# A change to a kernel

A Trainium2 kernel in raw Bass. Each change is traced through the code before it is run; then its result is given, and at the end why.

## The inputs

From the reference program:

~~~python
D_MODEL = 1024
BATCH = 1
SEQ = 256
DEPTH = 2
GRID_W = 64
CTX_LEN = 256
MIX_WIDTH = D_MODEL
DA_WIDTH = MIX_WIDTH // 2
DA_HEADS = 4
DA_VDIM = DA_WIDTH // DA_HEADS
DA_HEAD_DIM = DA_VDIM // 2
SG_WIDTH = MIX_WIDTH - DA_WIDTH
SG_GROUPS = 4
SG_GROUP_DIM = SG_WIDTH // SG_GROUPS
CHUNK = 128
Q_BLOCK = 128
ROPE_BASE = 10000.0
D_FF = 2816
N_EXPERTS = 8
TOP_K = 2
D_EXPERT = 3584
N_DENSE = (DEPTH + 1) // 2
N_MOE = DEPTH // 2
EPS = 1e-6
IN_COLS = 3 * DA_WIDTH + 2 * SG_WIDTH
kernel_name = "hybrid_diffattn_sgu_moe_dit"
_drawn_inputs = setup_inputs
def setup_inputs(seed: int = 0) -> dict:
    key = jax.random.key(seed)
    ks = jax.random.split(key, 28)
    f32 = jnp.float32
    nrm = lambda k, shape, s: (jax.random.normal(k, shape, f32) * s)
    gain = lambda k, shape: 1.0 + 0.05 * jax.random.normal(k, shape, f32)
    D = D_MODEL
    return {
        "x": nrm(ks[0], (BATCH, SEQ, D), 1.0),
        "c": nrm(ks[1], (BATCH, D), 1.0),
        "ctx": nrm(ks[2], (BATCH, CTX_LEN, D), 1.0),
        "c_ctx": nrm(ks[3], (D,), 1.0),
        "ada_w": nrm(ks[4], (DEPTH, D, 6 * D), 0.5 * D ** -0.5),
        "ada_b": nrm(ks[5], (DEPTH, 6 * D), 0.02),
        "pre_mix_g": gain(ks[6], (DEPTH, D)),
        "post_mix_g": gain(ks[7], (DEPTH, D)),
        "pre_ffn_g": gain(ks[8], (DEPTH, D)),
        "post_ffn_g": gain(ks[9], (DEPTH, D)),
        "w_in": nrm(ks[10], (DEPTH, D, IN_COLS), D ** -0.5),
        "w_out": nrm(ks[11], (DEPTH, MIX_WIDTH, D), MIX_WIDTH ** -0.5),
        "lam_q1": nrm(ks[12], (DEPTH, DA_HEAD_DIM), 0.1),
        "lam_k1": nrm(ks[13], (DEPTH, DA_HEAD_DIM), 0.1),
        "lam_q2": nrm(ks[14], (DEPTH, DA_HEAD_DIM), 0.1),
        "lam_k2": nrm(ks[15], (DEPTH, DA_HEAD_DIM), 0.1),
        "subln_g": gain(ks[16], (DEPTH, DA_VDIM)),
        "sg_ln_g": gain(ks[17], (DEPTH, SG_WIDTH)),
        "sg_ln_b": nrm(ks[18], (DEPTH, SG_WIDTH), 0.02),
        "sg_w": nrm(ks[19], (DEPTH, SG_GROUPS, CHUNK, CHUNK), CHUNK ** -0.5),
        "sg_b": 1.0 + nrm(ks[20], (DEPTH, SG_GROUPS, CHUNK), 0.02),
        "ffn_w1": nrm(ks[21], (N_DENSE, D, D_FF), D ** -0.5),
        "ffn_w3": nrm(ks[22], (N_DENSE, D, D_FF), D ** -0.5),
        "ffn_w2": nrm(ks[23], (N_DENSE, D_FF, D), D_FF ** -0.5),
        "router_w": nrm(ks[24], (N_MOE, D, N_EXPERTS), D ** -0.5),
        "moe_w1": nrm(ks[25], (N_MOE, N_EXPERTS, D, D_EXPERT), D ** -0.5),
        "moe_w3": nrm(ks[26], (N_MOE, N_EXPERTS, D, D_EXPERT), D ** -0.5),
        "moe_w2": nrm(ks[27], (N_MOE, N_EXPERTS, D_EXPERT, D), D_EXPERT ** -0.5),
    }
def setup_inputs(seed=0):
    import zlib
    import numpy as np
    out = dict(_drawn_inputs(seed))
    spreads = {}
    factors = {'lam_k2': 2.872, 'subln_g': 12.689, 'sg_ln_g': 3.564, 'sg_ln_b': 50.725, 'sg_b': 26.969}
    for name, (base, spread) in spreads.items():
        noise = np.random.default_rng([zlib.crc32(name.encode()), seed]).standard_normal(out[name].shape)
        drawn = base * np.exp(spread * noise) if base else spread * noise
        out[name] = __import__('jax').numpy.asarray(drawn.astype(out[name].dtype))
    for name, factor in factors.items():
        out[name] = (out[name] * factor).astype(out[name].dtype)
    return out
~~~

## The kernel

This version passes the check below. Parts that the changes do not touch are left out, as marked.

~~~python
from contextlib import ExitStack
import math
import numpy as np
import concourse.bass as bass
from concourse import mybir
F32 = mybir.dt.float32
F32R = mybir.dt.float32r
I32 = mybir.dt.int32
U32 = mybir.dt.uint32
ALU = mybir.AluOpType
ACT = mybir.ActivationFunctionType
AX = mybir.AxisListType
P = 128
D = 1024
KD = D // P
NB = 4
NLAT = 2
HEADS = 4
HD = 64
DA = 512
SG = 512
IN = 2560
FF = 2816
NE = 8
DE = 3584
EPS = 1e-6
SCALE = HD ** -0.5
UW = 1024
RAW = 8
RAW_E = 12
ADA_SEQ = [(0, 0, q) for q in range(4)] + [(0, p, h) for p in (3, 4) for h in range(2)]
ADA_AT = {2: 4, 4: 5, 6: 6, 7: 7}
QUARTERS = ((0,), (1, 2), (3,), ())
PARTS = [(0, 2), (1, 0), (1, 1), (0, 5), (1, 3), (1, 4), (1, 2), (1, 5)]
GATES = [i for i, (_, p) in enumerate(PARTS) if p in (2, 5)]
# ... lines 36 to 42 stand in the diff
CAT = (4, 5, 6, 7, 0, 1, 2, 3)
IN_ORDER = (0, 1, 2, 4, 3)
ORDER = {0: (2, 3, 0, 1), 1: (0, 1)}
NORM_AT = {0: 9, 1: 5}
MIX_AT = {0: (10, 11, 13, 15), 1: (7, 8)}
GATE_AT = {0: (11, 12, 14, 16), 1: (8, 9)}
BANK_W, BANK_O, BANK_UG, BANK_MIX = 3, 2, 4, 5
BANK_ADA = BANK_MIX
SPL = 4
AHEAD = SPL - 1
ATS = 6
STEPS = DE // 512
UE = 12 * STEPS
CAP = NLAT * P
XIN_AT = 40
YOUT_AT = 20
C_ID, C_TRIU, C_ONES, C_IOTA, C_SELC, C_COS, C_SIN = 0, 128, 256, 384, 392, 394, 522
C_END = 650
def constants():
    c = np.zeros((P, C_END), np.float32)
    c[:, C_ID:C_ID + P] = np.eye(P)
    c[:, C_TRIU:C_TRIU + P] = np.triu(np.ones((P, P)))
    c[:, C_ONES:C_ONES + P] = 1
    c[:, C_IOTA:C_IOTA + NE] = np.arange(NE)
    for q in range(4):
        for r in range(2):
            c[32 * q + r, C_SELC + r] = 1
    half = HD // 2
    inv = (np.float32(10000.0) ** (-np.arange(0, half, 2, dtype=np.float32) / np.float32(half))).astype(np.float32)
    tok = np.arange(NLAT * P)
    row, col = (tok // HD).astype(np.float32), (tok % HD).astype(np.float32)
    ar, ac = row[:, None] * inv, col[:, None] * inv
    ang = np.concatenate([ar, ar, ac, ac], -1)
    sgn = np.concatenate([-np.ones(16), np.ones(16)] * 2).astype(np.float32)
    cos, sin = np.cos(ang).astype(np.float32), np.sin(ang).astype(np.float32) * sgn
    c[:, C_COS:C_COS + 128] = cos.reshape(NLAT, P, HD).transpose(1, 0, 2).reshape(P, 128)
    c[:, C_SIN:C_SIN + 128] = sin.reshape(NLAT, P, HD).transpose(1, 0, 2).reshape(P, 128)
    return c
def ada_slot(l, t):
    return ADA_AT.get(t) if l == 0 else None
def acc_row(i, r):
    return 1 if i == GATES[3] else min(r, streams(i) - 1)
def streams(i):
    return 2 if PARTS[i] in ((0, 2), (0, 5), (1, 0), (1, 1)) else 1
class Unit:
    def __init__(self, k, kind, n, src, shape):
        self.k, self.src, self.shape = k, src, shape
        self.split, self.acc = kind == "s", kind == "c"
        self.s = n if kind == "s" else None
        self.a = n if kind == "a" else None
        self.c = n if kind == "c" else None
def plan_units(ada_w, w_in, w_out, w1, w3, w2):
    units, at, step_end = [], {}, {}
    n = dict(s=0, a=0, c=0)
    def add(key, src, split, shape, kind=None):
        kind = kind or ("s" if split else "a")
        u = Unit(len(units), kind, n[kind], src, shape)
        n[kind] += 1
        units.append(u)
        at.setdefault(key, []).append(u)
    def acc(count):
        for _ in range(count):
            i, k = n["c"] // KD, n["c"] % KD
            l, p = PARTS[i]
            add(("acc", i), ada_w[l][P * k:P * (k + 1), D * p:D * (p + 1)].rearrange("(k p) n -> p k n", p=P), False, (1, UW), "c")
    def tall(w, k0, nk, c0, nc_):
        return w[k0 * P:(k0 + nk) * P, c0:c0 + nc_].rearrange("(k p) n -> p k n", p=P)
    def ada(n0, n1):
        for n in range(n0, n1):
            l, part, half = ADA_SEQ[n]
# ... lines 113 to 118 left out
    for l in range(2):
# ... lines 120 to 140 left out
        if l == 0:
            i = 0
            for g, (c0, gc) in enumerate(GROUPS):
                for c in range(c0, c0 + gc, 2):
                    for key, w in (("w1", w1), ("w3", w3)):
                        for h in range(2):
                            add((key, c), tall(w[0], 4 * h, 4, P * c, 2 * P), True, (4, 256))
                            acc(FFN_ACC.get(i, 0))
                            i += 1
                for n2 in range(2):
                    for c in range(c0, c0 + gc, 2):
                        add(("w2", g, n2), tall(w2[0], c, 2, 512 * n2, 512), True, (2, 512))
                        acc(FFN_ACC.get(i, 0))
# ... lines 154 to 156 left out
def program(nc, x, c, ctx, c_ctx, ada_w, ada_b, pre_mix_g, post_mix_g, pre_ffn_g, post_ffn_g, w_in, w_out,
# ... lines 158 to 162 left out
    with ExitStack() as stack:
# ... lines 164 to 181 left out
        X = end[0]
# ... lines 183 to 254 left out
        ps = stack.enter_context(nc.psum_tensor("ps", [P, 8, 512], F32))
# ... lines 256 to 263 left out
        dve_ch, act_ch = sem("dve_ch"), sem("act_ch")
        S = {}
# ... lines 266 to 295 left out
        first_units = {"mix0": at["in", 0, IN_ORDER[0]][0].s, "ffn0": at["w1", 0][0].s, "mix1": at["in", 1, IN_ORDER[0]][0].s}
# ... lines 297 to 321 left out
        def scores(l, t):
            first = 0 if t % 2 == 0 else 6
            return ps[:, first:first + 2, 0:512 if items[l][t][0] < NLAT else 256]
# ... lines 325 to 343 left out
        def _(sp):
# ... lines 345 to 372 left out
            def experts(turn):
# ... lines 374 to 384 left out
                def expert(e, first, last):
                    for i, (w, s, n) in enumerate(expert_units()):
                        if first and turn and i == 0:
                            take_x(0)
                        if i == XIN_AT and not last:
                            if first and not turn:
                                sp.wait_ge(sg("x sent"), 16 * 2 * NLAT)
                            take_x(e + 1)
                        if i == YOUT_AT and not first:
# ... lines 394 to 513 left out
        def _(pe):
# ... lines 515 to 567 left out
            def keep_warm(n, out):
                for i in range(n):
                    pe.matmul(out, ident, ident, start=True, stop=True)
            def turn_h(key, nb, ks=range(KD)):
                for b in range(nb):
                    if key == "ffn1":
                        keep_warm(12 if b else 6, ps[:, 7, P * b:P * b + P])
# ... lines 575 to 579 left out
            def turn_block(key, b):
                pe.wait_ge(sg("xn " + key), b + 1)
                if key == "mix1" and b >= 2:
                    pe.wait_ge(sg("hT32 mix1"), KD)
                for k in range(KD):
                    if key == "mix1" and b == 0 and k == 4:
# ... lines 586 to 589 left out
            def project_after_ffn():
                def part(jn, u, i, blocks):
                    h, lo = (view(t, u) for t in split_at(u.s))
                    for kk in range(2):
                        k = 2 * i + kk
                        for b in blocks:
                            if jn + b // 2 == 0 or (jn == 1 and b == 2):
                                pe.wait_ge(sg("hT mix1"), k + 1 if jn == 0 else KD + max(k + 1, 4))
# ... lines 598 to 600 left out
                turn_block("mix1", 0)
                turn_block("mix1", 1)
# ... lines 603 to 607 left out
                for i in range(2):
                    pe.wait_ge(lo_done, us[i].s + 1)
                    part(1, us[i], i, (0, 1))
                    if i == 0:
                        turn_block("mix1", 2)
                        turn_block("mix1", 3)
# ... lines 614 to 831 left out
                            acc_sum(FFN_SUM[12 * g + 2 * (c - c0)], 4)
                        for wi, key in enumerate(("w1", "w3")):
                            if c >= 2:
                                pe.wait_ge(sg(("silu", "gated up")[wi]), c)
                            for i, u in enumerate(at[key, c]):
                                pe.wait_ge(lo_done, u.s + 1)
                                h, lo = (view(t, u) for t in split_at(u.s))
                                for ci in range(2):
                                    for kk in range(4):
                                        k = 4 * i + kk
                                        if c + wi + ci == 0:
                                            pe.wait_ge(sg("hT ffn0"), KD + k + 1)
                                        m = mm3(ps[:, 2 * wi + ci, :], h[:, kk, P * ci:P * ci + P], lo[:, kk, P * ci:P * ci + P],
                                                hT_hi[:, k, :], hT_lo[:, k, :], k == 0, k == KD - 1)
                                m.then_inc(unit_used, 1)
                    for n2 in range(2):
                        us = at["w2", g, n2]
                        if n2 == 0 and 12 * g + 4 in FFN_SUM:
                            part = FFN_SUM[12 * g + 4]
                            if part in MODS:
                                pe.wait_ge(sg("silu"), c0 + gc)
                                acc_turn(part, 1)
                                pe.wait_ge(sg("arow"), len(ADA_SEQ) + MODS.index(part) + 1)
                            else:
                                pe.wait_ge(sg("gate row"), GATES.index(part) + 1)
                        if 12 * g + 2 * gc + n2 * len(us) in FFN_SUM:
                            pe.wait_ge(sg("silu"), c0 + gc)
                            acc_sum(FFN_SUM[12 * g + 2 * gc + n2 * len(us)], 0)
                        if n2 == 1 and 12 * g + 2 * gc in FFN_SUM:
                            acc_turn(FFN_SUM[12 * g + 2 * gc], 1)
                        def product(i, b):
                            h, lo = (view(t, us[i]) for t in split_at(us[i].s))
                            if i == 0 and 2 * g + n2 > 0:
                                pe.wait_ge(sg("y sum"), NB * (2 * g + n2 - 1) + b + 1)
                            for kk in range(2):
                                a = (c0 + 2 * i + kk) % ATS
                                m = mm3(ps[:, 4 + b, :], at_hi[:, a, P * b:P * b + P], at_lo[:, a, P * b:P * b + P],
                                        h[:, kk, :], lo[:, kk, :], i == 0 and kk == 0, i == len(us) - 1 and kk == 1)
                            if i == len(us) - 1 and b < NB - 1:
                                m.then_inc(sg("y part"), 1)
                            return m
                        if g == len(groups) - 1 and n2:
                            for b in range(NB):
                                for i, u in enumerate(us):
                                    if b == 0:
                                        pe.wait_ge(lo_done, u.s + 1)
                                    m = product(i, b)
                                    if b == NB - 1:
                                        m.then_inc(unit_used, 1)
                        else:
                            for i, u in enumerate(us):
                                pe.wait_ge(lo_done, u.s + 1)
                                pe.wait_ge(sg("AT"), c0 + 2 * i + 2)
                                for b in range(NB):
                                    m = product(i, b)
                                m.then_inc(unit_used, 1)
            def route():
                pe.wait_ge(sg("ws in"), 16 * 3)
                for k in range(KD):
                    pe.wait_ge(sg("hT32 ffn1"), k + 1)
                    m = pe.matmul(ps[0:NE, 0, 0:NLAT * P], rw[:, k, :], hT32_late[:, k, 0:NLAT * P], start=(k == 0), stop=(k == KD - 1))
                m.then_inc(sg("logits"), 1)
                for tb in range(NLAT):
                    if tb:
                        pe.wait_ge(sg("logits"), 2)
                        for half in range(NLAT):
                            m = pe.transpose(ps[:, half, 0:NE], by_expert[0:NE, half, :], ident[0:NE, 0:NE])
                        m.then_inc(sg("logits"), 1)
                    for k in range(KD):
                        m = pe.transpose(ps[:, 4 + 2 * tb + k // 4, P * (k % 4):P * (k % 4) + P], hT32_late[:, k, P * tb:P * tb + P], ident)
# ... lines 902 to 907 stand in the diff
                pe.matmul(ps[:, 2, 0:8], triu_r[:, :], mask_r[:, 0:8], start=True, stop=True).then_inc(sg("ranks"), 1)
# ... lines 909 to 914 stand in the diff
                    for tb in range(NLAT):
                        m = pe.matmul(ps[:, 4 + k // 4, P * (k % 4):P * (k % 4) + P], hrow[:, tb, P * k:P * k + P], perm[:, tb, :],
                                      start=(tb == 0), stop=(tb == NLAT - 1))
                    if k % 4 == 3:
                        m.then_inc(sg("gathered"), 1)
            def turn_last():
                pe.wait_ge(sg("flag set"), 1)
                pe.wait_ge(sg("perm"), 2 * NLAT)
                for tb in range(NLAT):
                    m = pe.transpose(ps[:, 6, P * tb:P * tb + P], perm_last[:, tb, :], ident)
                m.then_inc(sg("ranks"), 1)
            def last_rows():
                pe.wait_ge(sg("gap exp"), 2)
                for tb in range(NLAT):
                    for half in range(2):
                        if tb == 0 and half:
                            pe.wait_ge(sg("y copied"), NE)
                        pe.matmul(ps[:, 2 * tb + half, :], turned_last[:, tb, :], ysb[:, 512 * half:512 * half + 512],
                                  start=True, stop=True).then_inc(sg("last rows"), 1)
            def gather(count):
                pe.wait_ge(sg("xe in"), count)
                for k in range(KD):
                    m = pe.transpose(ps[:, 2 + k // 4, P * (k % 4):P * (k % 4) + P], xe[:, P * k:P * k + P], ident)
                    if k % 4 == 3:
                        m.then_inc(sg("gathered"), 1)
            def experts(turn):
                base = NS0 + turn * NE * UE
                if turn:
                    gather(16 * NE * turn)
                else:
                    gather_first()
                def expert(e, first, last):
                    def took(s):
                        return e * UE + (base + s + 1)
                    def up(s, w):
                        for n in range(4):
                            i = (end_w1, end_w3)[w](s) - 3 + n
                            pe.wait_ge(lo_done, took(i))
                            if s + w == 0 and n % 2 == 0:
                                pe.wait_ge(sg("he"), e * 2 + (2 * NE * turn + 1 + n // 2))
                            for kk in range(2):
                                k = 2 * n + kk
                                r = [t[:, (base + i) % SPL, 512 * kk:512 * kk + 512] for t in (w_hi, w_lo)]
                                m = mm3(ps[:, 2 * (s % 2) + w, :], he_hi[:, k, :], he_lo[:, k, :], *r, k == 0, k == KD - 1)
                            m.then_inc(unit_used, 1)
                    def turn_a(s):
                        pe.wait_ge(sg("ae32"), e * STEPS + (STEPS * NE * turn + s + 1))
                        for j in range(4):
                            m = pe.transpose(ps[:, 4 + s % 2, P * j:P * j + P], ae32[:, s % 2, P * j:P * j + P], ident)
                        m.then_inc(sg("ae ps"), 1)
                    def down(s):
                        pe.wait_ge(sg("ae"), e * STEPS + (STEPS * NE * turn + s + 1))
                        for n in range(4):
                            if s == STEPS - 2 and n == 3:
                                turn_a(STEPS - 1)
                            i = end_w2(s) - 3 + n
                            pe.wait_ge(lo_done, took(i))
                            for n2 in range(2):
                                r = [t[:, (base + i) % SPL, 512 * n2:512 * n2 + 512] for t in (w_hi, w_lo)]
                                m = mm3(ps[:, 6 + n2, :], ae_hi[:, s % 2, P * n:P * n + P], ae_lo[:, s % 2, P * n:P * n + P],
                                        *r, s == 0 and n == 0, s == STEPS - 1 and n == 3)
                            m.then_inc(unit_used, 1)
                    for s in range(STEPS):
                        up(s, 0)
                        if s:
                            turn_a(s - 1)
                        up(s, 1)
                        if s == 0 and first and turn == 0:
                            turn_last()
                        if s == 1 and not (first and turn == 0):
# ... lines 985 to 999 left out
            for l in range(2):
# ... lines 1001 to 1003 left out
                if l == 0:
                    turn_block("ffn0", 2)
                    keep_warm(12, pair_at("ffn0", 1, 0)[:, P:2 * P])
# ... lines 1007 to 1018 left out
        def _(act):
# ... lines 1020 to 1097 left out
            def norm_after_ffn():
                first = first_units["mix1"]
# ... lines 1100 to 1102 left out
                pre_square("mix1", 1, 0, 0)
                pre_root("mix1", 0)
                pre_square("mix1", 1, 0, 1)
                pre_root("mix1", 1)
                ffn_square(1, 2)
                split_upto(first + 1)
                modulate_pair("mix1", 1, 0, 0, range(2))
                ffn_square(1, 3)
                modulate_pair("mix1", 1, 0, 0, (2, 3))
                post_root_pair(1)
                split_upto(first + 2)
                modulate_pair("mix1", 1, 0, 0, (4, 5))
                split_upto(first + 3)
                modulate_pair("mix1", 1, 0, 0, (6, 7))
                pre_square("mix1", 1, 0, 2)
                split_upto(first + 4)
                pre_root("mix1", 2)
                pre_square("mix1", 1, 0, 3)
                pre_root("mix1", 3)
                split_upto(first + 5)
                modulate_pair("mix1", 1, 0, 1, range(4))
                split_upto(first + 6)
                modulate_pair("mix1", 1, 0, 1, range(4, KD))
# ... lines 1126 to 1286 left out
            def experts(turn):
# ... lines 1288 to 1293 left out
                def expert(e, first, last):
                    done = [AHEAD + 1 if first and turn == 0 else 0]
# ... lines 1296 to 1300 left out
                    if not first:
# ... lines 1302 to 1358 left out
        def _(dve):
# ... lines 1360 to 1473 left out
                    a = mod_a[:, l, w, ks, :]
                    link(dve.tensor_tensor(a, new, col(part * KD), ALU.add))
                    ins = dve.scalar_tensor_tensor(out=a, in0=a, scalar=1.0, in1=col(48 + KD * w), op0=ALU.add, op1=ALU.mult)
                ins.then_inc(sg("ada fin"), 1)
            def pre_mean(key, b):
                dve.wait_ge(sg("ss " + key), b + 1)
                dve.tensor_scalar(st[:, 4 + b:5 + b], st[:, b:b + 1], 1.0 / D, EPS, ALU.mult, ALU.add).then_inc(sg("ms " + key), 1)
            def pre_scale(key, b):
                dve.wait_ge(sg("rt " + key), b + 1)
                link(dve.reciprocal(st[:, 12 + b:13 + b], st[:, 8 + b:9 + b]))
                dve.tensor_scalar(xn[:, b, :], xs[:, b, :], st[:, 12 + b:13 + b], None, ALU.mult).then_inc(sg("xn " + key), 1)
            def prenorm(key, nb, update):
                for t in range(nb + 2):
                    if t < nb:
                        update(t)
                    if 1 <= t <= nb:
                        pre_mean(key, t - 1)
                    if t >= 2:
                        pre_scale(key, t - 2)
            def split_h(key, ks):
                for k in ks:
                    dve.wait_ge(sg("hT32 " + key), k + 1)
                    link(dve.tensor_copy(hT_hi[:, k, :], hT32(key)[:, k, :]))
                    dve.tensor_tensor(hT_lo[:, k, :], hT32(key)[:, k, :], hT_hi[:, k, :].bitcast(F32), ALU.subtract)\
                        .then_inc(sg("hT " + key), 1)
            def split_pair(key, p, ks):
                o = slice(256 * p, 256 * p + 256)
                for k in ks:
                    dve.wait_ge(sg("hT32 " + key), KD * p + k + 1)
                    link(dve.tensor_copy(hT_hi[:, k, o], hT32(key)[:, k, o]))
                    dve.tensor_tensor(hT_lo[:, k, o], hT32(key)[:, k, o], hT_hi[:, k, o].bitcast(F32), ALU.subtract)\
                        .then_inc(sg("hT " + key), 1)
            def post_gates(key, half, which, dst, srcs, blocks):
                layer, n = int(key[-1]), len(srcs)
                dve.wait_ge(sg("gates in"), gates_in[gate_for[key]])
                for b in blocks:
                    dve.wait_ge(sg("ss " + key), half * n + b + 1)
                    o = slice(512 * half, 512 * half + 512)
                    dve.tensor_tensor(dst[:, b, o], srcs[b], gg[:, gate_at(layer, which, b // NLAT), o], ALU.mult)\
                        .then_inc(sg("z " + key), 1)
            def ffn_gates(half, blocks):
                post_gates("pf0", half, 1, y0, [y0[:, b, 512 * half:512 * half + 512] for b in range(NB)], blocks)
            def post_mean_pair(p):
                o, q = slice(20 + 2 * p, 22 + 2 * p), slice(16 + 2 * p, 18 + 2 * p)
                dve.wait_ge(sg("ss pf0"), NB + 2 * p + 2)
                link(dve.tensor_tensor(st[:, o], st[:, q], st[:, o], ALU.add))
                dve.tensor_scalar(st[:, o], st[:, o], 1.0 / D, EPS, ALU.mult, ALU.add).then_inc(sg("ms pf0"), 1)
            def post_root_pair(p):
                dve.wait_ge(sg("rt pf0"), p + 1)
                link(dve.reciprocal(st[:, 28 + 2 * p:30 + 2 * p], st[:, 24 + 2 * p:26 + 2 * p]))
                dve.wait_ge(sg("z pf0 context" if p else "z pf0"), 4)
            def ffn_add(g, n2, b):
                y = y0[:, b, 512 * n2:512 * n2 + 512]
                if b < NB - 1:
                    dve.wait_ge(sg("y part"), (NB - 1) * (2 * g + n2) + b + 1)
                else:
                    dve.wait_ge(unit_used, last_s(("w2", g, n2)) + 1)
                if g == 0:
                    dve.tensor_copy(y, ps[:, 4 + b, :]).then_inc(sg("y sum"), 1)
                else:
                    dve.wait_ge(sg("y sum"), NB * (2 * (g - 1) + n2) + b + 1)
                    dve.tensor_tensor(y, y, ps[:, 4 + b, :], ALU.add).then_inc(sg("y sum"), 1)
            def norm_after_ffn():
                first = first_units["mix1"]
                update = residual(y0, "x ffn")
                post_root_pair(0)
                last = len(groups) - 1
                update(0)
                update(1)
                pre_mean("mix1", 0)
# ... lines 1544 to 1551 stand in the diff
                post_mean_pair(1)
                split_pair("mix1", 0, (2, 3))
                split_upto(first + 2)
                split_pair("mix1", 0, (4, 5))
                split_upto(first + 3)
                split_pair("mix1", 0, (6, 7))
                post_root_pair(1)
                update(2)
                update(3)
                split_upto(first + 4)
                pre_mean("mix1", 2)
                pre_scale("mix1", 2)
                pre_mean("mix1", 3)
                pre_scale("mix1", 3)
                split_upto(first + 5)
                split_pair("mix1", 1, range(4))
                split_upto(first + 6)
                split_pair("mix1", 1, range(4, KD))
            def residual(src, done):
                def update(b):
                    dve.scalar_tensor_tensor(out=xs[:, b, :], in0=src[:, b, :], scalar=st[:, 28 + b:29 + b], in1=xs[:, b, :],
                                             op0=ALU.mult, op1=ALU.add).then_inc(sg(done), 1)
                    if done != "final x":
                        dve.wait_ge(sg(done), b + 1)
                return update
            def rope(l, b, t):
                cos = cst[:, C_COS + HD * b:C_COS + HD * b + HD].unsqueeze(1).to_broadcast([P, 8, HD])
                sin = cst[:, C_SIN + HD * b:C_SIN + HD * b + HD].rearrange("p (r f i) -> p r f i", r=2, f=2)
                src, tmp, turned = proj[:, b, DA * t:DA * t + DA], rtmp[:, 0:DA], rtmp[:, DA:2 * DA]
                pair = src.rearrange("p (h r f i) -> p h r f i", r=2, f=2, i=16)
                tv = tmp.rearrange("p (h r f i) -> p h r f i", r=2, f=2, i=16)
                dve.tensor_tensor(turned.rearrange("p (h d) -> p h d", d=HD), src.rearrange("p (h d) -> p h d", d=HD), cos, ALU.mult)
                for f in range(2):
                    link(dve.tensor_tensor(tv[:, :, :, f, :], pair[:, :, :, 1 - f, :],
                                           sin[:, :, f, :].unsqueeze(1).to_broadcast([P, 8, 2, 16]), ALU.mult))
                dve.tensor_tensor(src, turned, tmp, ALU.add).then_inc(sg("rope"), 1)
                dve.wait_ge(sg("rope"), 2 * NLAT * l + NLAT * t + b + 1)
            def spatial_stats(l, b):
                link(dve.bn_stats(st2[:, 104:110], proj[:, b, 4 * DA:5 * DA]))
                link(dve.bn_aggr(st[:, 48 + 2 * b:50 + 2 * b], st2[:, 104:110]))
            def spatial_root(l, nb):
                dve.tensor_scalar(st[:, 40:40 + nb], st[:, 49:49 + 2 * nb:2], EPS, None, ALU.add).then_inc(sg("ln ms"), 1)
            def project_in(l):
                for jn, j in enumerate(IN_ORDER[:2]):
                    for n, u in enumerate(at["in", l, j]):
                        split_upto(u.s + AHEAD)
                        if jn == 1 and n >= NLAT:
                            dve.wait_ge(sg("proj%d" % l), proj_n[l][0])
                            rope(l, n - NLAT, 0)
                split_upto(at["in", l, IN_ORDER[2]][3].s)
                dve.wait_ge(sg("proj%d" % l), proj_n[l][1])
                for b in range(NLAT):
                    rope(l, b, 1)
                split_upto(at["in", l, IN_ORDER[3]][3].s)
                if l == 0:
                    lambdas()
            def gate(l, i):
                b = out_blocks(l)[i]
                dve.wait_ge(sg("mixed"), NB * l + i + 1)
                dve.wait_ge(sg("proj%d" % l), proj_n[l][3] + i + 1)
                for g in range(4):
                    u = proj[:, b, 3 * DA + P * g:3 * DA + P * g + P]
                    ins = dve.scalar_tensor_tensor(out=u, in0=ps[:, BANK_MIX, P * g:P * g + P], scalar=pcol[:, l, 64 + g:65 + g],
                                                   in1=u, op0=ALU.add, op1=ALU.mult)
                ins.then_inc(sg("gated"), 1)
            def attend(l):
                its = items[l]
                n = len(its)
                nb = len(out_blocks(l))
                for t in range(n + LAG + 1):
# ... lines 1622 to 1724 left out
                            ffn_add(g, n2, b)
                            if ends and n2:
                                ffn_gates(1, (b,))
                        if ends and n2:
                            post_mean_pair(0)
                        elif ends:
                            ffn_gates(0, (0, 1))
            def route():
                lg, mx, idf = rs[:, 0:16], rs[:, 16:32], rs[:, 32:48]
                oh = rs[:, 48:80].rearrange("p (j t e) -> p j t e", j=2, t=NLAT)
                first_slot = rs[:, 96:112]
                dve.tensor_copy(triu_r[:, :], triu)
                dve.tensor_copy(ones_r[:, :], ones).then_inc(sg("route consts"), 1)
                link(dve.tensor_scalar(first_slot.rearrange("p (t e) -> p t e", e=NE), iota[:, 0:NE].unsqueeze(1).to_broadcast([P, NLAT, NE]),
                                       float(CAP), -1.0, ALU.mult, ALU.add))
                dve.wait_ge(sg("logits"), 1)
                dve.tensor_copy(by_expert[0:NE, :, :], ps[0:NE, 0, 0:NLAT * P].rearrange("e (t n) -> e t n", t=NLAT)).then_inc(sg("logits"), 1)
                dve.wait_ge(sg("logits"), 3)
                link(dve.tensor_copy(lg.rearrange("p (t e) -> p t e", e=NE), ps[:, 0:NLAT, 0:NE]))
                for tb in range(NLAT):
                    o = slice(8 * tb, 8 * tb + 8)
                    link(dve.max(mx[:, o], lg[:, o]))
                    link(dve.max_index(idx[:, tb, :], mx[:, o], lg[:, o]))
                link(dve.tensor_copy(idf, idx[:, :, :].rearrange("p t e -> p (t e)")))
                for tb in range(NLAT):
                    for j in range(2):
                        link(dve.tensor_scalar(oh[:, j, tb, :], iota[:, 0:8], idf[:, 8 * tb + j:8 * tb + j + 1], None, ALU.is_equal))
                    dve.tensor_tensor(rs[:, 80 + tb:81 + tb], mx[:, 8 * tb + 1:8 * tb + 2], mx[:, 8 * tb:8 * tb + 1], ALU.subtract)\
                        .then_inc(sg("gap"), 1)
                dve.tensor_tensor(mask_r[:, :], rs[:, 48:64], rs[:, 64:80], ALU.add).then_inc(sg("mask"), 1)
                dve.wait_ge(sg("ranks"), 1)
                rank0 = rs[:, 32:34]
                link(dve.tensor_tensor(rank0, ps[:, 2, 0:2 * NE:NE], mask_r[:, 0:2 * NE:NE].bitcast(F32), ALU.mult))
                for tb in range(NLAT):
                    dve.tensor_scalar(perm[:, tb, :], ps[:, 2, P:2 * P], rank0[:, tb:tb + 1], None, ALU.is_equal).then_inc(sg("perm"), 1)
                slot = rs[:, 112:128]
                link(dve.tensor_tensor(slot, ps[:, 2, 0:16], first_slot, ALU.add))
                chosen = rs[:, 0:32]
                link(dve.tensor_tensor(chosen.rearrange("p (j n) -> p j n", j=2), rs[:, 48:80].rearrange("p (j n) -> p j n", j=2),
                                       slot.unsqueeze(1).to_broadcast([P, 2, 16]), ALU.mult))
                link(dve.tensor_reduce(rs[:, 92:96], chosen.rearrange("p (n e) -> p n e", e=NE), AX.X, ALU.add))
                dve.tensor_copy(dest[:, :], rs[:, 92:96]).then_inc(sg("dest"), 1)
                dve.wait_ge(sg("ranks"), 2)
                link(dve.tensor_reduce(rs[:, 90:91], ps[:, 3, 0:8], AX.X, ALU.max))
                dve.tensor_copy(flag[:, :], rs[:, 90:91]).then_inc(sg("flag set"), 1)
                dve.wait_ge(sg("flag set"), 1)
            def token_gates():
                rank_last = rs[:, 34:36]
                link(dve.tensor_tensor(rank_last, ps[:, 2, NE - 1:2 * NE:NE], mask_r[:, NE - 1:2 * NE:NE].bitcast(F32), ALU.mult))
                for tb in range(NLAT):
                    dve.tensor_scalar(perm_last[:, tb, :], ps[:, 2, P:2 * P], rank_last[:, tb:tb + 1], None, ALU.is_equal)
                dve.wait_ge(sg("gap exp"), 1)
                link(dve.tensor_scalar(rs[:, 84:86], rs[:, 82:84], 1.0, None, ALU.add))
                link(dve.reciprocal(rs[:, 86:88], rs[:, 84:86]))
                link(dve.tensor_tensor(rs[:, 88:90], rs[:, 86:88], rs[:, 82:84], ALU.mult))
                once, part, others, last = rs[:, 36:37], rs[:, 0:4], rs[:, 4:8], rs[:, 8:10]
                link(dve.tensor_scalar(once, rs[:, 90:91], P + 0.5, None, ALU.is_le))
                link(dve.scalar_tensor_tensor(out=part, in0=rs[:, 48 + NE - 1:80:NE], scalar=once, in1=rs[:, 86:90], op0=ALU.mult, op1=ALU.mult))
                link(dve.tensor_tensor(last, part[:, 0:2], part[:, 2:4], ALU.add))
                for tb in range(NLAT):
                    dve.tensor_scalar(perm_last[:, tb, :], perm_last[:, tb, :], last[:, tb:tb + 1], None, ALU.mult).then_inc(sg("perm"), 1)
                link(dve.tensor_tensor(others, rs[:, 86:90], part, ALU.subtract))
            def split_he(n, bank=2):
                for half in range(2):
                    dve.wait_ge(sg("he hi"), n + (half + 1))
                    he = he_hi[:, 4 * half:4 * half + 4, :].bitcast(F32)
                    dve.tensor_tensor(he_lo[:, 4 * half:4 * half + 4, :], ps[:, bank + half, :].rearrange("p (k t) -> p k t", t=P), he,
                                      ALU.subtract).then_inc(sg("he"), 1)
            def experts(turn):
                base = turn * NE * UE
# ... lines 1795 to 1801 stand in the diff
                        for i in range(done[0], min(i1, UE - 1) + 1):
                            split_lo(NS0 + base + i, expert_raw(i), e * UE + (NS0 + base + i + 1))
                        done[0] = max(done[0], i1 + 1)
                    split_to(AHEAD)
                    def lo_a(s):
                        dve.wait_ge(sg("ae hi"), e * STEPS + (STEPS * NE * turn + s + 1))
                        dve.tensor_tensor(ae_lo[:, s % 2, :], ps[:, 4 + s % 2, :], ae_hi[:, s % 2, :].bitcast(F32), ALU.subtract)\
# ... lines 1809 to 1814 stand in the diff
                        dve.wait_ge(sg("silu e"), e * STEPS + (STEPS * NE * turn + s + 1))
                        dve.wait_ge(unit_used, e * UE + (NS0 + base + end_w3(s) + 1))
                        dve.tensor_tensor(ae32[:, s % 2, :], sge[:, s % 2, :], ps[:, 2 * (s % 2) + 1, :], ALU.mult)\
                            .then_inc(sg("ae32"), 1)
                        if s == 0 and first and turn == 0:
                            dve.wait_ge(sg("ranks"), 3)
                            dve.tensor_copy(turned_last[:, :, :], ps[:, 6, 0:NLAT * P].rearrange("p (t n) -> p t n", t=NLAT))
                        if s:
                            split_to(end_w2(s - 1) + AHEAD - (s == STEPS - 1))
                    lo_a(STEPS - 1)
                    split_to(UE - 1)
                    if not last:
                        split_he(e * 2 + (2 * NE * turn + 2))
                expert(0, True, False)
                if turn == 0:
                    busiest.append(dve.value_load(flag[0:1, 0:1], min_val=0, max_val=NLAT * P))
                with dve.Fori(1, NE - 1) as e:
                    expert(e, False, False)
                expert(NE - 1, False, True)
            prenorm("mix0", NB, lambda b: None)
            for c in range(4):
                ada_copy(c, ADA)
                ada_finish(c, ADA)
                if c == 0:
                    take(at["in", 0, IN_ORDER[0]][c].k + 1)
                split_h("mix0", (2 * c, 2 * c + 1))
                if c:
                    take(at["in", 0, IN_ORDER[0]][c].k + 1)
            for l in range(2):
                nb = len(out_blocks(l))
                project_in(l)
                attend(l)
                split_cat(l, nb, range(4, KD))
                split_upto(last_s(("out", l, 1)))
                key = "pm%d" % l
                post_gates(key, 0, 0, zmix, [ps[:, 2 * b, :] for b in out_blocks(l)], out_blocks(l))
                for b in out_blocks(l):
                    dve.wait_ge(sg("ss " + key), nb + b + 1)
                    link(dve.tensor_tensor(st[:, 20 + b:21 + b], st[:, 16 + b:17 + b], st[:, 20 + b:21 + b], ALU.add))
                    dve.tensor_scalar(st[:, 20 + b:21 + b], st[:, 20 + b:21 + b], 1.0 / D, EPS, ALU.mult, ALU.add)\
                        .then_inc(sg("ms " + key), 1)
                    dve.tensor_tensor(zmix[:, b, 512:1024], ps[:, 2 * b + 1, :], gg[:, gate_at(l, 0, b // NLAT), 512:1024], ALU.mult)\
                        .then_inc(sg("z " + key), 1)
                    dve.wait_ge(sg("rt " + key), b + 1)
                    link(dve.reciprocal(st[:, 28 + b:29 + b], st[:, 24 + b:25 + b]))
                    dve.wait_ge(sg("z " + key), nb + b + 1)
                    if l == 0:
                        dve.wait_ge(s_x, 16 * 2 * NB)
                    residual(zmix, "x mix%d" % l)(b)
                    if l == 0 and b >= 2:
                        split_pair("ffn0", 0, (0, 1) if b == 2 else (4, 5))
                    pre_mean("ffn%d" % l, b)
                    if l == 0 and b == 2:
                        split_pair("ffn0", 0, (2,))
                    pre_scale("ffn%d" % l, b)
                    if l == 0 and b == 2:
                        split_upto(first_units["ffn0"])
                        split_pair("ffn0", 0, (3,))
                if l == 0:
                    split_pair("ffn0", 0, (6, 7))
                    for k in range(KD):
                        split_pair("ffn0", 1, (k,))
                        if k in (3, 5, 7):
                            split_upto(first_units["ffn0"] + k // 2)
                    ffn()
                    norm_after_ffn()
            for i in range(2):
                split_lo(NS0 + i, expert_raw(i), NS0 + i + 1)
            route()
            split_lo(NS0 + 2, expert_raw(2), NS0 + 3)
# ... lines 1885 to 1947 left out
~~~

## The check

Each version is built for the chip and then run in the instruction-level simulator with its race detector on. The run must end, and the outputs must be finite and agree with the reference within bounds. A version can fail by a data race, a semaphore race, a deadlock, NaN or inf, wrong values, a read of memory that it has not written, or a refusal by the build. The simulator fills memory that was never written with NaN and refuses most reads of bytes that still belong to an earlier tile.

## Change 1, to the kernel above

~~~diff
--- before.py
+++ after.py
@@ -36,7 +36,7 @@
 MODS = [i for i in range(len(PARTS)) if i not in GATES]
 FFN_SUM = {16: 1, 28: 2, 40: 3, 52: 4, 60: 5}
 GROUPS = ((0, 4), (4, 4), (8, 4), (12, 4), (16, 6))
-FFN_ACC = {**{i: 1 for i in (*range(4, 12), *range(20, 28), *range(32, 40))}, **{i: 2 for i in (*range(44, 48), *range(56, 60))}}
+FFN_ACC = {**{i: 1 for i in (*range(4, 12), *range(20, 28), *range(32, 40), *range(44, 52))}, **{i: 2 for i in range(56, 60)}}
 GATE_STEP = 0
 LAST_GATE_STEP = 3
 LAG = 2
@@ -902,6 +902,7 @@
                     m.then_inc(sg("hT ps ffn1"), 1)
                 pe.wait_ge(sg("route consts"), 1)
                 pe.matmul(ps[:, 2, P:2 * P], ones_r[:, :], triu_r[:, :], start=True, stop=True)
+                keep_warm(7, ps[:, 3, 2 * P:3 * P])
                 pe.wait_ge(sg("mask"), 1)
                 pe.matmul(ps[:, 2, 8:16], ones_r[:, :], mask_r[:, 0:8], start=True, stop=False)
                 pe.matmul(ps[:, 2, 8:16], triu_r[:, :], mask_r[:, 8:16], start=False, stop=True)
@@ -909,6 +910,7 @@
                 pe.matmul(ps[:, 3, 0:8], ones_r[:, :], mask_r[:, 0:8], start=True, stop=False)
                 pe.matmul(ps[:, 3, 0:8], ones_r[:, :], mask_r[:, 8:16], start=False, stop=True).then_inc(sg("ranks"), 1)
             def gather_first():
+                keep_warm(3, ps[:, 3, 2 * P:3 * P])
                 pe.wait_ge(sg("hrow"), NLAT)
                 pe.wait_ge(sg("perm"), NLAT)
                 for k in range(KD):
@@ -1544,8 +1546,8 @@
                 ffn_add(last, 1, 2)
                 pre_scale("mix1", 0)
                 pre_mean("mix1", 1)
+                pre_scale("mix1", 1)
                 split_upto(first + 1)
-                pre_scale("mix1", 1)
                 ffn_add(last, 1, 3)
                 part_columns(FFN_SUM[12 * last + 2 * groups[last][1]], 1)
                 split_pair("mix1", 0, (0, 1))
@@ -1795,7 +1797,6 @@
                 split_he(2 * NE * turn, 2 if turn else 4)
                 if turn == 0:
                     split_lo(NS0 + AHEAD, expert_raw(AHEAD), NS0 + AHEAD + 1)
-                    token_gates()
                 def expert(e, first, last):
                     done = [AHEAD + 1 if first and turn == 0 else 0]
                     def split_to(i1):
@@ -1809,6 +1810,8 @@
                             .then_inc(sg("ae"), 1)
                     for s in range(STEPS):
                         split_to(end_w1(s) + AHEAD)
+                        if s == 0 and first and turn == 0:
+                            token_gates()
                         if s:
                             lo_a(s - 1)
                         split_to(end_w3(s) + AHEAD)
~~~

### Trace

1. Hunks in order.
 - `FFN_ACC`: slots 48–51 gain one accumulation unit each, and 44–47 drop from two to one.
 - `route` on PE: seven `keep_warm` matmuls into `ps[:, 3, 256:384]`, before `wait_ge(sg("mask"), 1)`.
 - `gather_first` on PE: three `keep_warm` matmuls into the same columns, before its waits on "hrow" and "perm".
 - `norm_after_ffn` on DVE: `pre_scale("mix1", 1)` moves ahead of `split_upto(first + 1)`.
 - `experts` on DVE: `token_gates()` moves into expert 0, step 0, after `split_to(end_w1(0) + AHEAD)`. It touches bank 2, `rs`, `perm_last` and "perm".

2. Unit count. Before: 8+8+8+4·2+4·2 = 40. After: 8+8+8+8+4·2 = 40, which is five parts of KD = 8. Part 4 now occupies 44–51 and `FFN_SUM` sums it at 52. Is the last unit placed before the sum? With twelve slots in each of groups 0 to 3, slot 51 is the last at c=16 of group 4. `acc(FFN_ACC.get(i, 0))` follows that unit's `add`, while `acc_sum(FFN_SUM[52], 4)` is issued at c=18. Part 3 has the same layout, 32–39 summed at 40, as does part 2 at 20–27 and 28. Part 5 stays at 56–59 with its sum at 60. The accumulator's own waits are left out; the printed placement is in order.

3. DVE `pre_scale("mix1", 1)` waits on "rt mix1" ≥ 2. Could ACT need the delayed split first? ACT runs `pre_square(...0,1)` and `pre_root("mix1", 1)` before its own `split_upto(first + 1)`, and `pre_mean("mix1", 1)` still precedes the scale. `xs` block 1 comes from `update(1)`, earlier. No cycle appears.

4. `token_gates` reads `ps[:, 2, ...]`. Which PE write reuses bank 2? `gather_first` writes 4 and 5; `up(0, w)` writes 0 and 1; `up(1, 0)` writes 2. Before that, PE runs `turn_last()` at s=0, with `wait_ge(sg("perm"), 2 * NLAT)`, value 4. Route gives two increments; the other two come at the end of `token_gates`, after its linked bank-2 read and the perm comparisons on the same inputs. The reuse is held back.

5. Does that wait lock against the move? If the three weights follow in fours, `end_w1(0)` = 3 and the split runs to unit 6, needing unit 2's slot back. `up(0, 0)` releases units 0–3 one at a time and waits only on "he", already produced by `split_he`. `token_gates` then runs, the splits for `up(0, 1)` follow, and `turn_last` comes after. DVE's "ranks" ≥ 3 wait stands later still. "gap exp" ≥ 1 is now awaited later than before. No cycle.

6. Route's seven warm matmuls. Earlier bank-3 readers include the post-mix gate at block 1 (`ps[:, 2 * b + 1, :]`), ACT's squares and ACT's `modulate_h("ffn1", 1, 1, NLAT)` at k=3. DVE awaited "ss pm1" and "z pm1" for that block before `route`, and PE waits for "route consts" first. PE has also awaited "hT32 ffn1" for every k in `route`, so bank 3 is free. The later `start=True` product into columns 0:8 is on PE's ordered queue.

7. `gather_first`'s three matmuls. PE writes `ps[:, 3, 0:8]` and increments "ranks" to 2; the next printed bank-3 write is `keep_warm(3, ps[:, 3, 2 * P:3 * P])`, with no wait in front. DVE does `wait_ge(sg("ranks"), 2)`, then `tensor_reduce(rs[:, 90:91], ps[:, 3, 0:8], ...)`. What makes PE wait for that reduce? "flag set" follows it, but PE first waits on that in `turn_last`, after `up(0, 1)`. The waits on "hrow" and "perm" ≥ 2 stand after the warm-up, and that "perm" count precedes the reduce anyway.

8. The columns 256–383 and 0–7 do not overlap, so no value is damaged by address. Both span all 128 partitions of bank 3, however. The Trainium skill's PSUM page says a TensorE write and a VectorE access in the same bank and quadrant collide even at disjoint columns, and asks for guarding by bank. Any call-site code between `route` and `experts` on PE is left out; no printed line orders the pair.

9. Ranking: the unordered bank-3 write against the DVE reduce is the only fault found. DVE has several operations between "ranks" 1 and the reduce, so timing may separate them, but no semaphore does. A race report for bank 3 is the forecast; doubt rests on whether disjoint columns are flagged.

Verdict before the run: it fails with a data race (chance of passing: 40 in 100).

### Result

The version failed with a data race.

~~~text
PsumBankConflict: PSUM bank conflict (core 0): DVE READ(ps) and the earlier PE WRITE(ps) both use PSUM bank 3, partitions 0-31, and nothing orders them: the earlier instruction is PE instruction #3395 and engine DVE is only synchronized with PE instructions through #3392.
Prior Instruction I-6605 :  PE Matmult out=[dt.float32@ps_set+1792:[[4096, 128], [1, 128]]] in=[dt.float32@cst_56_set:[[650, 128], [1, 128]], dt.float32@cst_56_set:[[650, 128], [1, 128]]] start_tensor_calc=True stop_tensor_calc=True tile_size=(128, 128) tile_position=(0, 0) 
Current Instruction I-16092 : DVE TensorReduce wait:S[ranks]>=2 out=[dt.float32@rs_66_set+90:[[128, 128], [1, 1]]] in=[dt.float32@ps_set+1536:[[4096, 128], [1, 8]]] op=AluOpType.max axis=AxisListType.X  update:S[dve_ch]++1
~~~

## Trying a fix

Step 7 found it: I-6605, PE #3395, writes `ps_set+1792`, bank 3 column 256, while DVE's I-16092 reads bank 3; "ranks" ≥ 2 covers only through #3392. The warm-up needs a bank DVE has finished with: bank 0, read last before "mask"; PE has awaited that.

~~~diff
--- before.py
+++ after.py
@@ -911,5 +911,5 @@
                 pe.matmul(ps[:, 3, 0:8], ones_r[:, :], mask_r[:, 8:16], start=False, stop=True).then_inc(sg("ranks"), 1)
             def gather_first():
-                keep_warm(3, ps[:, 3, 2 * P:3 * P])
+                keep_warm(3, ps[:, 0, 2 * P:3 * P])
                 pe.wait_ge(sg("hrow"), NLAT)
                 pe.wait_ge(sg("perm"), NLAT)
~~~

DVE's printed bank-0 reads in `route`, into `by_expert` and `lg`, precede its "mask" increment, and `route` awaits that count before `gather_first`. The next printed bank-0 writer is `up(0, 0)`, on the same PE queue and starting afresh, so no sum is damaged. No count changes. The remaining risks are a left-out reader of bank 0 and the moved `token_gates`, whose "gap exp" producer is not printed; neither looks likely. Chance of passing: 87 in 100.

The patched version passed the check.

The run confirms that bank 0 is free of DVE at this point; the patched version was not run on a chip. The patch cures the fault: the three warm matmuls keep their place ahead of the waits on "hrow" and "perm", with no wait added and no part of the change given up. The forecast's risks, a left-out bank-0 reader and the unprinted "gap exp" producer, did not show. No hunk was run alone.

## Why change 1 failed

The deciding rule is that ordering goes by bank and quadrant, not by address; the Trainium skill's PSUM page states it, and the check applies it.

Before the change, PE's next printed bank-3 write after the "ranks" products was in `up(1, 1)`. That stands behind `pe.wait_ge(sg("flag set"), 1)` in `turn_last`, and DVE raises "flag set" only after the reduce.

On a chip the page says overlapping accesses raise `PSUM_COLLISION` and mostly return wrong read data. Several DVE operations stand between "ranks" 1 and the reduce, so whether the two overlap in time is not shown (not run).

The trace in hindsight. The forecast was right, and for the real cause: steps 7 and 8 found the unguarded bank-3 write.

Step 5 is false in "waits only on "he"": `up` also has `pe.wait_ge(lo_done, took(i))`. Units 0 to 3 are already split by then, so its conclusion stands. Its "the splits for `up(0, 1)` follow" is also inexact: by its own count units 4 to 6 are split before `token_gates()`, and only unit 7 follows.

The result settles step 9's doubt, since disjoint columns are flagged, and step 8's doubt about the unseen call site, since the message says "nothing orders them". The patched version keeps the moved `token_gates()` and `pre_scale`, the new `FFN_ACC` and the seven matmuls, so the conclusions of steps 2 to 6 hold there. Step 5 assumed `end_w1(0)` = 3, and steps 2 and 6 leaned partly on left-out lines.

To carry over. When matmuls are added after a matmul whose semaphore releases a VectorE or ScalarE access, check that every such access to the PSUM bank and quadrants they write is ordered before or after them, even at disjoint columns: an increment that starts a reader does not make PE wait for it.
